# A change to a kernel

A Trainium2 kernel in Tile. Each change is traced through the code before it is run; then its result is given, and at the end why.

## The inputs

From the reference program:

~~~python
D_MODEL = 1024
BATCH = 1
SEQ = 512
DEPTH = 1
CHUNK = 64
Q_BLOCK = 128
PLE_DIM = 256
D_MIX = D_MODEL
D_ATTN = D_MIX // 2
D_CONV = D_MIX - D_ATTN
N_HEADS_A = 4
HEAD_DIM_V = D_ATTN // N_HEADS_A
HEAD_DIM_QK = HEAD_DIM_V // 2
CONV_WIDTH = 3
N_IN_PARTS = 8
D_IN = 4 * D_ATTN + 4 * D_CONV
EPS = 1e-6
SUBLN_EPS = 1e-5
DEPTH_2 = 2
N_A_LAYERS = DEPTH_2 // 2
N_B_LAYERS = DEPTH_2 - N_A_LAYERS
CHUNK_2 = 128
A_WIDTH = 2 * D_MODEL
A_GROUPS = 8
A_GROUP_CH = A_WIDTH // A_GROUPS
HEAD_DIM = 64
N_Q_HEADS = D_MODEL // HEAD_DIM
N_KV_HEADS = 4
Q_PER_KV = N_Q_HEADS // N_KV_HEADS
B_WIDTH = N_Q_HEADS * HEAD_DIM
KV_WIDTH = N_KV_HEADS * HEAD_DIM
WINDOW = 128
BLOCK = 128
_drawn_inputs = setup_inputs
def setup_inputs(seed=0):
    out = dict(first_inputs(seed))
    for name, value in second_inputs(seed + 1).items():
        if name != "x":
            out[name + "_2"] = value
    return out
def setup_inputs(seed=0):
    import zlib
    import numpy as np
    out = dict(_drawn_inputs(seed))
    spreads = {}
    factors = {'lambda_k1': 2.773,
     'lambda_q2': 2.922,
     'subln_gain': 13.305,
     'post_norm_gain': 8.912,
     'ple_norm_gain': 17.183,
     'a_ln_g_2': 17.826,
     'a_ln_b_2': 42.163,
     'a_b_s_2': 4.994,
     'a_pre_g_2': 2.682,
     'a_post_g_2': 4.545,
     'kv_norm_g_2': 3.906,
     'b_sinks_2': 30.096,
     'b_pre_g_2': 4.098,
     'b_post_g_2': 17.644}
    for name, (base, spread) in spreads.items():
        noise = np.random.default_rng([zlib.crc32(name.encode()), seed]).standard_normal(out[name].shape)
        drawn = base * np.exp(spread * noise) if base else spread * noise
        out[name] = __import__('jax').numpy.asarray(drawn.astype(out[name].dtype))
    for name, factor in factors.items():
        out[name] = (out[name] * factor).astype(out[name].dtype)
    return out
~~~

## The kernel

This version passes the check below.

~~~python
import heapq
import math
from contextlib import ExitStack
import concourse.bass as bass
import concourse.tile as tile
from concourse import mybir
from concourse.masks import make_identity
from concourse._compat import with_exitstack
F32 = mybir.dt.float32
F32R = mybir.dt.float32r
AF = mybir.ActivationFunctionType
ALU = mybir.AluOpType
AX = mybir.AxisListType
PSUM = bass.MemoryType.PSUM
P = 128
T = 512
NT = T // P
KD = 8
EPS = 1e-6
SUBLN_EPS = 1e-5
NEG = -1e30
RING = 81
WRAW = 3
WHL = 3
AHEAD_RAW = 5
AHEAD_HL = 2
LAG_S = 2
F_HALF = 6
POOL_NORM = True
POOL_RES = ()
HB_AT = 7
POOL_ST6 = False
DENSE_B = (0, 1, 2, 3, 4, 5, 6, 7, 8, 9, 10, 11, 12, 13, 14, 15)
ORDER_B = tuple((pr, b) for pr in range(2) for b in range(4))
AHEAD_END = 1
H_START = 8000
LAM_AT = 40000
WIDE = ('an', 'n1', 'n3', 'n4', 'n6')
LAT = 130.0
KLATE = 3
BANKS = 7
PACE_A, PACE_B, PACE_LN, PACE_H = 4500, 3500, 8000, 7000
WARM = 10
V_PRE, V_POST, V_PLE, V_APRE, V_APOST, V_KV, V_BPRE = (8 * i for i in range(7))
V_LNG, V_LNB = 56, 72
V_SUB = 88
V_CONV = 89
NVEC = 101
H_NSL, H_ISL, H_QSC = 0, 16, 32
NCST = 40
HALF = (slice(0, 256), slice(256, 512))
SLOPE_A = [2.0 ** (-8 * (h + 1) / 4) for h in range(4)]
SLOPE_B = [2.0 ** (-8.0 * (h + 1) / 16) for h in range(16)]
R_SINK = 0
R_LAM = 16
NROW = 16 + 256
KEPT = [("a_w_out", i) for i in range(8 + 2 * (F_HALF - 4), 16)] + [("w_kv", i) for i in range(4)]
SEQ = (
    [("w_in", i) for i in (0, 1, 2, 3, 4, 5, 8, 9, 10, 11, 6, 7, 12, 13, 14, 15)]
    + [("w_in", 16 + 4 * part + h) for h in range(4) for part in range(4)]
    + [("w_out", i) for i in range(8)]
    + [("w_ple", i) for i in range(2)]
    + [("w_gate", i) for i in range(8)]
    + [("a_w_in", i) for i in range(16)]
    + [("a_w_in", 16 + 16 * z + f) for f in range(16) for z in range(2)]
    + [("a_w_out", i) for i in range(16)]
    + [("w_kv", i) for i in range(4)]
    + [("b_w_in", i) for i in DENSE_B]
    + [("b_w_out", i) for i in (*range(8), *range(8))]
)
KEPT = {i for i, w in enumerate(SEQ) if w in KEPT} | set(range(len(SEQ) - 2, len(SEQ)))
class Flow:
    def __init__(self):
        self.eng = dict(pe=0.0, dve=0.0, act=0.0, pool=0.0, dma=0.0, sp=0.0)
        self.ready = {}
        self.heap, self.conds = [], []
        self.seq = 0
    @property
    def t(self):
        return self.eng["pe"]
    def at(self, aps):
        return max((self.ready.get(a.tensor.name, 0.0) + LAT for a in aps), default=0.0)
    def op(self, engine, cost, out, ins, after=0.0):
        end = max(self.eng[engine], self.at(ins), after) + cost
        self.eng[engine] = end
        for o in out:
            self.ready[o.tensor.name] = end
    def spawn(self, gen):
        self.seq += 1
        self._step(gen, self.seq)
    def _step(self, gen, seq):
        try:
            w = next(gen)
        except StopIteration:
            return
        if callable(w):
            self.conds.append((w, seq, gen))
        else:
            at = self.t + w if isinstance(w, (int, float)) else self.at(w)
            heapq.heappush(self.heap, (at, seq, gen))
    def _poll(self):
        again = True
        while again:
            again = False
            for c in list(self.conds):
                if c[0]():
                    self.conds.remove(c)
                    self._step(c[2], c[1])
                    again = True
    def tick(self):
        while self.heap and self.heap[0][0] <= self.t:
            _, seq, gen = heapq.heappop(self.heap)
            self._step(gen, seq)
        self._poll()
    def until(self, cond):
        self._poll()
        while not cond():
            at, seq, gen = heapq.heappop(self.heap)
            self.eng["pe"] = max(self.t, at)
            self._step(gen, seq)
            self._poll()
    def drain(self):
        self.until(lambda: not self.heap and not self.conds)
@with_exitstack
def block(ctx: ExitStack, tc: tile.TileContext, xT, pT, w_in, w_out, w_ple, w_gate, a_w_in, a_w_out,
          w_kv, b_w_in, b_w_out, vecs, rows, bs_rows, gp_rows, csts, w_sT, tri, tabA, tabB, out):
    nc = tc.nc
    drams = dict(w_in=w_in, w_out=w_out, w_ple=w_ple, w_gate=w_gate, a_w_in=a_w_in, a_w_out=a_w_out,
                 w_kv=w_kv, b_w_in=b_w_in, b_w_out=b_w_out)
    const = ctx.enter_context(tc.tile_pool(name="const", bufs=1))
    ring = ctx.enter_context(tc.tile_pool(name="ring", bufs=RING))
    wraw = ctx.enter_context(tc.tile_pool(name="wraw", bufs=WRAW))
    whl = ctx.enter_context(tc.tile_pool(name="whl", bufs=WHL))
    small = ctx.enter_context(tc.tile_pool(name="small", bufs=6))
    psum = ctx.enter_context(tc.tile_pool(name="psum", bufs=8, space=PSUM))
    F = Flow()
    uid = [0]
    def nm(s):
        uid[0] += 1
        return f"{s}_{uid[0]}"
    def rt(name, dt=F32):
        return ring.tile([P, T], dt, tag="r", name=nm(name))
    def rt2(name):
        return rt(name + "h", F32R), rt(name + "l", F32R)
    live = [0]
    COUNTED = ("kv", "bsc", "btr", "bpv", "ht", "b_w_in")
    def pst(name):
        live[0] += name in COUNTED
        return psum.tile([P, T], F32, tag="ps", name=nm(name))
    def pfree(n=1):
        live[0] -= n
    def banks(n):
        return lambda: live[0] + n <= BANKS
    def sm(name, n):
        return small.tile([P, n], F32, tag=f"s{n}", name=nm(name))
    def size(a):
        return math.prod(a.shape[1:])
    def is_ap(*args):
        return [a for a in args if not isinstance(a, (int, float, type(None)))]
    def act(o, a, func, bias=0.0, scale=1.0, accum_out=None, after=0.0):
        nc.scalar.activation(o, a, func, bias=bias, scale=scale, accum_out=accum_out)
        ex = is_ap(bias, scale, accum_out)
        F.op("act", 80 + 0.84 * size(o) + 93 * len(ex), [o] + is_ap(accum_out), [a] + is_ap(bias, scale), after)
    def stt(o, a, sc, b, op0, op1):
        nc.vector.scalar_tensor_tensor(o, a, sc, b, op0, op1)
        F.op("dve", 70 + 1.04 * size(o) + 65 * len(is_ap(sc)), [o], [a, b] + is_ap(sc))
    def tt(o, a, b, op, after=0.0):
        nc.vector.tensor_tensor(o, a, b, op)
        F.op("dve", 70 + 1.04 * size(o), [o], [a, b], after)
    def ptt(o, a, b, op):
        nc.gpsimd.tensor_tensor(o, a, b, op)
        F.op("pool", 350 + 260 * size(o) if op == ALU.pow else 100 + 2.4 * size(o), [o], [a, b])
    def ts(o, a, s0, s1, op0, op1=None):
        if op1 is None:
            nc.vector.tensor_scalar(o, a, s0, None, op0)
        else:
            nc.vector.tensor_scalar(o, a, s0, s1, op0, op1)
        F.op("dve", 70 + 0.8 * size(o), [o], [a] + is_ap(s0, s1))
    def addmax(o, a, b, s0, mx):
        nc.vector.tensor_tensor_reduce(o, a, b, 1.0, s0, ALU.add, ALU.max, mx)
        F.op("dve", 90 + 1.04 * size(o), [o, mx], [a, b] + is_ap(s0))
    def recip(o, a):
        nc.vector.reciprocal(o, a)
        F.op("dve", 70 + 8 * size(o), [o], [a])
    def vcopy(o, a):
        nc.vector.tensor_copy(o, a)
        F.op("dve", 70 + 0.8 * size(o), [o], [a])
    def dma(q, o, a, kb=256):
        q.dma_start(o, a)
        F.eng["dma"] = max(F.eng["dma"], F.t) + kb * 2.9
        F.ready[o.tensor.name] = F.eng["dma"] + 2000
    def mm(o, a, b, start, stop, cost=None):
        nc.tensor.matmul(o, a, b, start=start, stop=stop)
        F.op("pe", cost or max(107.0, 2 + b.shape[-1] / 2.4), [o], [a, b])
    def mm3(o, a, b, first, last):
        (ah, al), (bh, bl) = a, b
        mm(o, ah, bh, first, False)
        mm(o, ah, bl, False, False)
        mm(o, al, bh, False, last)
    def transpose(o, a):
        nc.tensor.transpose(o, a, ident)
        F.op("pe", 114, [o], [a])
    raws, hls, wpos = {}, {}, [0, 0, 0, 0]
    def wsplit(n):
        raw = raws.pop(n)
        t0 = F.t
        if n in KEPT:
            his, los = [[rt("wk", F32R) for _ in range(2)] for _ in range(2)]
        else:
            hi = whl.tile([P, 1024], F32R, tag="hi", name=nm("whi"))
            lo = whl.tile([P, 1024], F32R, tag="lo", name=nm("wlo"))
            his, los = [[w[:, :512], w[:, 512:]] for w in (hi, lo)]
        for c in range(2):
            r = raw[:, c * 512:(c + 1) * 512]
            act(his[c], r, AF.Copy, after=t0)
            yield [his[c]]
            if wpos[3] < n:
                yield lambda: wpos[3] >= n
            tt(los[c], r, his[c].bitcast(F32), ALU.subtract, after=t0)
        def part(a, n):
            return his[a // 512][:, a % 512:a % 512 + n], los[a // 512][:, a % 512:a % 512 + n]
        hls[n] = part
        wpos[3] = n + 1
        wload(wpos[2] - 1)
    def wload(cur):
        while wpos[0] < min(len(SEQ), cur + AHEAD_RAW + 1) and wpos[3] >= wpos[0] - WRAW + 1:
            name, i = SEQ[wpos[0]]
            raw = wraw.tile([P, 1024], F32, tag="raw", name=nm("raw"))
            raws[wpos[0]] = raw
            if wpos[0] < 3:
                for k in range(2):
                    c = slice(k * 512, k * 512 + 512)
                    dma(nc.sync, raw[:, c], drams[name][i][:, c])
                    dma(nc.sync, x[2 * wpos[0] + k], xT[2 * wpos[0] + k])
                if wpos[0] == 2:
                    for k in (6, 7):
                        dma(nc.sync, x[k], xT[k])
                    for o, a in ((row, rows), (tbA, tabA), (cst, csts), (tbB, tabB)):
                        dma(nc.sync, o, a)
            else:
                dma(nc.sync, raw, drams[name][i], 512)
            wpos[0] += 1
    def wfill(cur):
        wload(cur)
        while wpos[1] < min(len(SEQ), cur + AHEAD_HL + 1 + (AHEAD_END if cur >= len(SEQ) - 6 else 0)):
            wpos[1] += 1
            F.spawn(wsplit(wpos[1] - 1))
    def wget(name, i):
        cur = wpos[2]
        assert SEQ[cur] == (name, i), (SEQ[cur], name, i)
        wfill(cur)
        wpos[2] += 1
        need(hls, cur)
        return hls.pop(cur)
    def need(d, *keys):
        F.until(lambda: all(k in d for k in keys))
        return d[keys[0]]
    def hneed(d, k, half):
        if half is None:
            return need(d, k)
        a = need(d, (k, half))
        return [t[:, HALF[half]] for t in a]
    def fm(name, c0, acts, n=KD, half=None, ws=None):
        if name in COUNTED:
            F.until(lambda: live[0] < 8)
        o = pst(name)
        if half is not None:
            o = o[:, HALF[half]]
        for k in range(n):
            if k % 8 == 0:
                w = ws[k // 8] if ws else wget(name, c0 + k // 8)
            a = hneed(acts, k, half)
            mm3(o, w(k % 8 * P, P), a, k == 0, k == n - 1)
            F.tick()
        return o
    def ko(name, c0, acts, n=KD, half=None):
        os = [pst(name) for _ in range(4)]
        if half is not None:
            os = [o[:, HALF[half]] for o in os]
        for k in range(n):
            if k % 2 == 0:
                w = wget(name, c0 + k // 2)
            a = hneed(acts, k, half)
            for i, (p, q) in enumerate(((0, 0), (0, 1), (1, 0)) if k == 0 else ()):
                for f in range(4):
                    mm(os[f], w(f * P, P)[p], a[q], i == 0, False)
            for f in range(4):
                if k:
                    mm3(os[f], w(k % 2 * 512 + f * P, P), a, False, k == n - 1)
                F.tick()
        return os
    def tm(name, c0, acts):
        os = [pst(name) for _ in range(NT)]
        for k in range(KD):
            if k % 2 == 0:
                w = wget(name, c0 + k // 2)
            a = need(acts, k)
            for t in range(NT):
                q = slice(t * P, (t + 1) * P)
                mm3(os[t], (a[0][:, q], a[1][:, q]), w(k % 2 * 512, 512), k == 0, k == KD - 1)
                F.tick()
        return os
    def gsplit(src, d, key, name, gain=None, dst=None):
        hi, lo = dst or rt2(name)
        if gain is None:
            act(hi, src, AF.Copy)
        else:
            act(hi, src, AF.Copy, scale=gain)
        yield [hi]
        if gain is None:
            tt(lo, src, hi.bitcast(F32), ALU.subtract)
        else:
            stt(lo, src, gain, hi.bitcast(F32), ALU.mult, ALU.subtract)
        if d is not None:
            d[key] = (hi, lo)
    class Stat:
        def __init__(self, n=KD, add2=None):
            self.total = n
            self.add2 = add2 or tt
            self.acc, self.n = [None] * 2, [0] * 2
        def add(self, src, half=None):
            c, hs = (slice(0, T), (0, 1)) if half is None else (HALF[half], (half,))
            sq = rt("sq")
            act(sq[:, c], src if src.shape[-1] == c.stop - c.start else src[:, c], AF.Square)
            yield [sq]
            n = self.n[hs[0]]
            for h in hs:
                self.n[h] += 1
            if n == 0:
                for h in hs:
                    self.acc[h] = sq
            else:
                a = self.acc[hs[0]]
                self.add2(a[:, c], a[:, c], sq[:, c], ALU.add)
    def cols(accs, n, eps, half=None):
        ts_ = range(NT) if half is None else (2 * half, 2 * half + 1)
        o = pst("st")
        for t in ts_:
            mm(o[:, t:t + 1], accs[t // 2][:, t * P:(t + 1) * P], ones, True, True, 214)
        var = sm("var", NT)
        c = slice(ts_[0], ts_[-1] + 1)
        ts(var[:, c], o[:, c], 1.0 / n, eps, ALU.mult, ALU.add)
        r = small.tile([P, NT], F32, tag="rstd", name=nm("rstd"), bufs=4)
        ptt(r[:, c], var[:, c], mhalf[:, c], ALU.pow)
        return r
    def bcast(r, half=None):
        o = pst("bc")
        for t in range(NT) if half is None else (2 * half, 2 * half + 1):
            mm(o[:, t * P:(t + 1) * P], r[:, t:t + 1].to_broadcast([P, P]), ident, True, True, 224)
        return o
    def bcast_wide(r, out):
        rh = small.tile([P, NT], F32R, tag="rh", name=nm("rh"), bufs=2)
        rl = small.tile([P, NT], F32R, tag="rl", name=nm("rl"), bufs=2)
        vcopy(rh, r)
        tt(rl, r, rh.bitcast(F32), ALU.subtract)
        ds = rt2("dg")
        for d, h in zip(ds, (rh, rl)):
            v = d.rearrange("p (t c) -> p t c", c=P)
            ptt(v, ident.unsqueeze(1).to_broadcast([P, NT, P]), h.bitcast(F32).unsqueeze(2).to_broadcast([P, NT, P]),
                ALU.mult)
        yield list(ds)
        o = pst("bc")
        mm(o, onesr, ds[0], True, False)
        mm(o, onesr, ds[1], False, True)
        out.append(o)
    def norm(stat, d, name, n=1024, eps=EPS, copy=True, half=None):
        key = name if half is None else (name, half)
        yield lambda: all(stat.n[h] == stat.total for h in ((0, 1) if half is None else (half,)))
        yield stat.acc if half is None else [stat.acc[half]]
        r = cols(stat.acc, n, eps, half)
        d[name + "c" if half is None else (name + "c", half)] = r
        yield [r]
        if name in WIDE:
            os = []
            yield from bcast_wide(r, os)
            o = os[0]
        else:
            o = bcast(r, half)
        if copy:
            rb = rt(name + "rb")
            act(rb, o, AF.Copy)
            d[key] = rb
        else:
            d[key] = o
    D = {}
    x = [rt("x") for _ in range(KD)]
    vec = const.tile([P, NVEC], F32, name="vec")
    nc.sync.dma_start(vec, vecs)
    row = const.tile([P, NROW], F32, name="row")
    cst = const.tile([P, NCST], F32, name="cst")
    tbA = const.tile([P, T], F32, name="tbA")
    tbB = const.tile([P, 256], F32, name="tbB")
    ident = const.tile([P, P], F32, name="ident")
    make_identity(nc, ident)
    ones = const.tile([P, 1], F32, name="ones")
    nc.vector.memset(ones, 1.0)
    onesq = const.tile([P, P], F32, name="onesq")
    nc.vector.memset(onesq, 1.0)
    onesr = const.tile([P, P], F32R, name="onesr")
    nc.vector.tensor_copy(onesr, onesq)
    mhalf = const.tile([P, 16], F32, name="mhalf")
    nc.vector.memset(mhalf, -0.5)
    def v1(base, j):
        return vec[:, base + j:base + j + 1]
    def half_silu2(ps, rb, name, d, key):
        z = rt(name)
        tt(z, ps, rb, ALU.mult)
        if name == "bz":
            pfree()
        th = rt(name + "t")
        act(th, z, AF.Tanh, scale=0.5)
        yield [th]
        o = rt(name + "s")
        stt(o, th, 1.0, z, ALU.add, ALU.mult)
        d[key] = o
    h1 = {}
    wload(0)
    warm = pst("warm")
    for _ in range(WARM):
        nc.tensor.matmul(warm[:, :P], onesq, onesq, start=True, stop=True)
    st = Stat()
    def first_stat(k):
        yield 1500 * k
        yield from st.add(x[k])
    w = None
    for k in range(KD):
        if k < 2 * WHL:
            if k % 2 == 0:
                w = wsplit(k // 2)
                next(w)
                wpos[1] += 1
        hi, lo = rt2("h1")
        act(hi, x[k], AF.Copy, scale=v1(V_PRE, k))
        if k < 2 * WHL:
            next(w, None)
        stt(lo, x[k], v1(V_PRE, k), hi.bitcast(F32), ALU.mult, ALU.subtract)
        h1[k] = hi, lo
    for k in range(KD):
        F.spawn(first_stat(k))
    F.spawn(norm(st, D, "n1"))
    lambda_init = 0.8 - 0.6 * math.exp(-0.3 * 0)
    nlam = const.tile([P, 1], F32, name="nlam")
    gsub = const.tile([P, 1], F32, name="gsub")
    hg = const.tile([P, KD], F32, name="hg")
    def lam():
        yield LAM_AT
        pr = small.tile([P, 64], F32, tag="lampr", name="lampr", bufs=1)
        ls = sm("ls", 2)
        for i in range(2):
            c = R_LAM + 128 * i
            tt(pr, row[:, c:c + 64], row[:, c + 64:c + 128], ALU.mult)
            nc.vector.tensor_reduce(ls[:, i:i + 1], pr, AX.X, ALU.add)
        le = sm("le", 2)
        act(le, ls, AF.Exp)
        yield [le]
        tt(nlam, le[:, 1:2], le[:, 0:1], ALU.subtract)
        ts(nlam, nlam, lambda_init, None, ALU.subtract)
        ts(gsub, vec[:, V_SUB:V_SUB + 1], 0.5 * (1.0 - lambda_init), None, ALU.mult)
        ts(hg, vec[:, V_PLE:V_PLE + KD], 0.5, None, ALU.mult)
        D["lam"] = True
    F.spawn(lam())
    Q, K, V = {}, {}, {}
    LO, HI = slice(0, 64), slice(64, 128)
    def move(o, a):
        nc.sync.dma_start(o.bitcast(F32), a.bitcast(F32))
        F.eng["dma"] = max(F.eng["dma"], F.t) + 128 * 2.9
        F.eng["sp"] = max(F.eng["sp"], F.at([a]), F.t) + 560
        F.ready[o.tensor.name] = F.eng["sp"] + 2000
    def ev_q2(o, scale, rb, d, key):
        yield lambda: rb in D
        f = rt("ev")
        stt(f, o, scale, D[rb], ALU.mult, ALU.mult)
        pfree()
        got = {}
        yield from gsplit(f, got, 0, "q")
        h, l = got[0]
        yield [l]
        s1 = rt("qs", F32R)
        move(s1[HI], h[HI])
        move(s1[LO], l[HI])
        yield [s1]
        move(h[HI], l[LO])
        d[key] = [h, s1]
    def ev_k2(o, rb, d, key):
        yield lambda: rb in D
        f = rt("ev")
        tt(f, o, D[rb], ALU.mult)
        pfree()
        got = {}
        yield from gsplit(f, got, 0, "k")
        yield [got[0][1]]
        if key == 1:
            yield lambda: KLATE in QB
        second = [rt("kh", F32R), rt("kl", F32R)]
        for a, k in zip(got[0], second):
            move(k[LO], a[HI])
            move(k[HI], a[HI])
        yield second
        for a in got[0]:
            move(a[HI], a[LO])
        d[key] = [list(got[0]), second]
    def ev_q(o, scale, rb, d, key):
        yield lambda: rb in D
        f = rt("ev")
        stt(f, o, scale, D[rb], ALU.mult, ALU.mult)
        st = [rt("qs", F32R) for _ in range(2)]
        act(st[0][LO], f[LO], AF.Copy)
        act(st[1][HI], f[HI], AF.Copy)
        yield st
        tt(st[0][HI], f[LO], st[0][LO].bitcast(F32), ALU.subtract)
        tt(st[1][LO], f[HI], st[1][HI].bitcast(F32), ALU.subtract)
        d[key] = st
    def ev_k(o, rb, d, key):
        yield lambda: rb in D
        f = rt("ev")
        tt(f, o, D[rb], ALU.mult)
        got = []
        for a, b in ((LO, HI), (HI, LO)):
            kh = rt("kh", F32R)
            act(kh[a], f[a], AF.Copy)
            vcopy(kh[b], f[a])
            got.append([kh])
        yield [got[0][0], got[1][0]]
        for i, (a, b) in enumerate(((LO, HI), (HI, LO))):
            kl = rt("kl", F32R)
            for c in (a, b):
                tt(kl[c], f[a], got[i][0][a].bitcast(F32), ALU.subtract)
            got[i].append(kl)
        d[key] = got
    def scores(o, q, k):
        mm(o, q, k[0], True, False)
        mm(o, q, k[1], False, True)
    def ev_rows(o, t, d, key):
        f = rt("ev")
        ts(f, o, D["n1c"][:, t:t + 1], None, ALU.mult)
        yield from gsplit(f, d, key, "v")
    A, MIX, SZA, done = {}, {}, {}, [0] * 4
    def attn_unit(h, b):
        kk = (b + 1) * P
        qs = slice(b * P, (b + 1) * P)
        nmx = sm("nmx", 2)
        ssum = sm("ssum", 2)
        es = []
        for m in range(2):
            o = pst("sc")
            scores(o[:, :kk], Q[h][m][:, qs], [a[:, :kk] for a in K[h][m]])
            es.append(o)
        yield es
        for m in range(2):
            o = es[m]
            es[m] = rt("s")
            addmax(es[m][:, :kk], o[:, :kk], tbA[:, T - kk:], -3e38, nmx[:, m:m + 1])
        neg = sm("neg", 2)
        ts(neg, nmx, -SLOPE_A[h], None, ALU.mult)
        for m in range(2):
            act(es[m][:, :kk], es[m][:, :kk], AF.Exp, bias=neg[:, m:m + 1], scale=SLOPE_A[h],
                accum_out=ssum[:, m:m + 1])
        yield es
        yield lambda: "lam" in D
        rs = sm("rs", 2)
        recip(rs, ssum)
        tt(rs[:, 1:2], rs[:, 1:2], nlam, ALU.mult)
        ts(es[0][:, :kk], es[0][:, :kk], rs[:, 0:1], None, ALU.mult)
        stt(es[0][:, :kk], es[1][:, :kk], rs[:, 1:2], es[0][:, :kk], ALU.mult, ALU.add)
        yield [es[0]]
        if (h, 0) not in A:
            for j in range(NT):
                A[h, j] = rt2("pt")
        o = pst("tr")
        for j in range(b + 1):
            js = slice(j * P, (j + 1) * P)
            transpose(o[:, js], es[0][:, js])
        for j in range(b + 1):
            act(A[h, j][0][:, qs], o[:, j * P:(j + 1) * P], AF.Copy)
        yield [A[h, b][0]]
        for j in range(b + 1):
            tt(A[h, j][1][:, qs], o[:, j * P:(j + 1) * P], A[h, j][0][:, qs].bitcast(F32), ALU.subtract)
        done[h] += 1
        if done[h] == NT:
            yield [A[h, NT - 1][1]]
            yield from attn_pv(h)
    def attn_pv(h):
        yield lambda: all(j in V for j in range(NT))
        yield [a for j in range(NT) for a in V[j]]
        o = pst("pv")
        d = slice(h * P, (h + 1) * P)
        for j in range(NT):
            c = slice(j * P, T)
            ph, pl = A.pop((h, j))
            mm3(o[:, c], [a[:, d] for a in V[j]], (ph[:, c], pl[:, c]), j == 0, j == NT - 1)
        yield [o]
        sq = rt("asq")
        act(sq, o, AF.Square)
        yield [sq]
        r = cols([sq, sq], P, SUBLN_EPS)
        yield [r]
        if "an" in WIDE:
            os = []
            yield from bcast_wide(r, os)
            bc = os[0]
        else:
            bc = bcast(r)
        rb = rt("anrb")
        act(rb, bc, AF.Copy)
        yield [rb]
        at = rt("at")
        stt(at, o, gsub, rb, ALU.mult, ALU.mult)
        yield lambda: h in SZA
        tt(at, at, SZA[h], ALU.mult)
        yield [at]
        yield from gsplit(at, MIX, 3 + h, "ya")
    def attn_master():
        for h in range(4):
            yield lambda: h in Q and h in K
            yield [K[h][1][1], Q[h][1]]
            for b in range(NT):
                F.spawn(attn_unit(h, b))
                yield PACE_A
    C = {}
    def ev_mul(o, rb, key):
        f = rt(key[0])
        tt(f, o, rb, ALU.mult)
        C[key] = f
        return
        yield
    def conv(h, o, rb):
        uf = rt("uf")
        tt(uf, o, rb, ALU.mult)
        g = rt("g")
        ptt(g, C.pop(("c", h)), uf, ALU.mult)
        yield [g]
        cv = rt("cv")
        act(cv, g, AF.Copy, scale=v1(V_CONV, 8 + h))
        yield [cv]
        for i in (1, 2):
            stt(cv[:, i:], g[:, :T - i], v1(V_CONV, 8 - 4 * i + h), cv[:, i:], ALU.mult, ALU.add)
        yield lambda: ("b", h) in C
        b = C.pop(("b", h))
        tt(cv, cv, b, ALU.mult)
        yield lambda: ("z", h) in C
        tt(cv, cv, C.pop(("z", h)), ALU.mult)
        yield [cv]
        yield from gsplit(cv, MIX, h if h < 3 else 7, "yc")
    def ev_b(o, rb, key):
        f = rt("b")
        stt(f, o, 0.5, rb, ALU.mult, ALU.mult)
        C[key] = f
        return
        yield
    os = ko("w_in", 0, h1)
    for h in range(4):
        F.spawn(ev_q(os[h], 64 ** -0.5 / SLOPE_A[h], "n1", Q, h))
    F.spawn(attn_master())
    for h in range(2):
        F.spawn(ev_k(fm("w_in", 4 + h, h1), "n1", K, h))
    for t, o in enumerate(tm("w_in", 8, h1)):
        F.spawn(ev_rows(o, t, V, t))
    for h in range(2, 4):
        F.spawn(ev_k(fm("w_in", 4 + h, h1), "n1", K, h))
    rb1 = need(D, "n1")
    for h in range(4):
        F.spawn(half_silu2(fm("w_in", 12 + h, h1), rb1, "za", SZA, h))
    for h in range(4):
        F.spawn(half_silu2(fm("w_in", 16 + h, h1), rb1, "zc", C, ("z", h)))
        F.spawn(ev_b(fm("w_in", 20 + h, h1), rb1, ("b", h)))
        F.spawn(ev_mul(fm("w_in", 24 + h, h1), rb1, ("c", h)))
        F.spawn(conv(h, fm("w_in", 28 + h, h1), rb1))
    def ev_out(o, ys, st, base, f, half=None):
        c = slice(0, T) if half is None else HALF[half]
        if f not in ys:
            ys[f] = rt("y")
        sq = st.add(o, half)
        w = next(sq)
        act(ys[f][:, c], o, AF.Copy, scale=v1(base, f))
        yield w
        yield from sq
    def residual(res, ys, key, xs, sp, gain, half=None):
        dk = key if half is None else (key, half)
        c = slice(0, T) if half is None else HALF[half]
        yield lambda: dk in D
        yield [D[dk]]
        rb = D[dk][:, c]
        prev = None
        tt(ys[0][:, c], ys[0][:, c], rb, ALU.mult)
        for f in range(KD):
            y = ys[f]
            if f + 1 < KD:
                tt(ys[f + 1][:, c], ys[f + 1][:, c], rb, ALU.mult)
            if f not in xs:
                xs[f] = y
                sp["t", f] = rt2("res")
            o = y
            (ptt if f in POOL_RES else tt)(o[:, c], y[:, c], res[f][:, c], ALU.add)
            hi, lo = sp["t", f]
            act(hi[:, c], o[:, c], AF.Copy, scale=1.0 if gain is None else v1(gain, f))
            if prev is not None:
                res_lo(*prev)
            prev = (o[:, c], hi[:, c], lo[:, c], gain, f, sp, half)
            yield [y]
        yield [prev[1]]
        res_lo(*prev)
    def res_lo(o, hi, lo, gain, f, sp, half):
        if gain is None:
            tt(lo, o, hi.bitcast(F32), ALU.subtract)
        else:
            stt(lo, o, v1(gain, f), hi.bitcast(F32), ALU.mult, ALU.subtract)
        sp[f if half is None else (f, half)] = sp["t", f]
    xr = [rt("xr") for _ in range(KD)]
    for k in range(KD):
        dma(nc.sync, xr[k], xT[k])
    PP = {}
    for k in range(2):
        t = rt("p")
        dma(nc.sync, t, pT[k])
        F.spawn(gsplit(t, PP, k, "p"))
    st, ys = Stat(), {}
    for f, o in enumerate(ko("w_out", 0, MIX)):
        F.spawn(ev_out(o, ys, st, V_POST, f))
    for f in range(4, 8):
        F.spawn(ev_out(fm("w_out", f, MIX), ys, st, V_POST, f))
    F.spawn(norm(st, D, "n2", copy=False))
    X2, G2, E = {}, {}, {}
    F.spawn(residual(xr, ys, "n2", X2, G2, None))
    st_e = Stat()
    def ev_e(o, f):
        e = rt("e")
        act(e, o, AF.Copy)
        E["raw", f] = e
        yield lambda: all(k in G2 for k in range(KD))
        yield 700 * f
        yield from st_e.add(e)
    def e_norm():
        yield from norm(st_e, D, "n3")
        for f in range(KD):
            e = E.pop(("raw", f))
            stt(e, e, hg[:, f:f + 1], D["n3"], ALU.mult, ALU.mult)
            E[f] = e
            yield [e]
    for c in range(2):
        w = wget("w_ple", c)
        for i in range(4):
            o = pst("e")
            for k in range(2):
                mm3(o, w((i * 2 + k) * P, P), need(PP, k), k == 0, k == 1)
                F.tick()
            F.spawn(ev_e(o, c * 4 + i))
    F.spawn(e_norm())
    X3, H2 = {}, {}
    st4 = Stat()
    def ev_gate(o, f):
        th = rt("th")
        act(th, o, AF.Tanh, scale=0.5)
        yield [th]
        yield lambda: f in E
        stt(th, th, 1.0, E.pop(f), ALU.add, ALU.mult)
        y = rt("x3")
        tt(y, th, X2.pop(f), ALU.add)
        X3[f] = y
        yield [y]
        yield from gsplit(y, H2, f, "h2", v1(V_APRE, f))
        yield from st4.add(y)
    for f, o in enumerate(ko("w_gate", 0, G2)):
        F.spawn(ev_gate(o, f))
    for f in range(4, 8):
        F.spawn(ev_gate(fm("w_gate", f, G2), f))
    F.spawn(norm(st4, D, "n4"))
    VR, VN, BN, S = {}, {}, {}, {}
    def ev_gv(o, t, c):
        yield lambda: "n4c" in D
        f = rt("gv")
        act(f, o, AF.Gelu_apprx_tanh, scale=D["n4c"][:, t:t + 1])
        VR[t, c] = f
        yield [f]
        if c == 0:
            BN[t] = small.tile([P, 4, 6], F32, tag="bns", name=nm("bns"), bufs=4)
        nc.vector.bn_stats(BN[t][:, c], f)
        F.op("dve", 600, [BN[t]], [f])
        if c == 3:
            mv = small.tile([P, 2], F32, tag="mv", name=nm("mv"), bufs=4)
            nc.vector.bn_aggr(mv, BN[t])
            F.op("dve", 100, [mv], [BN[t]])
            var = sm("lnv", 1)
            ts(var, mv[:, 1:2], EPS, None, ALU.add)
            r = small.tile([P, 1], F32, tag="lnr", name=nm("lnr"), bufs=4)
            ptt(r, var, mhalf[:, :1], ALU.pow)
            BN["mv", t] = (mv, r)
    def ln(c):
        for t in range(NT):
            yield lambda: ("mv", t) in BN
            mv, r = BN["mv", t]
            f = VR.pop((t, c))
            ts(f, f, mv[:, 0:1], r, ALU.subtract, ALU.mult)
            F.spawn(gsplit(f, VN, (t, c), "vn"))
            yield [f]
    def ln_all():
        for c in range(4):
            yield from ln(c)
            yield PACE_LN
    def spatial_weights():
        wst = [rt("wst"), rt("wst")]
        trit = const.tile([P, P], F32, name="trit")
        dma(nc.sync, trit, tri, 64)
        for i in range(2):
            dma(nc.sync, wst[i], w_sT[i])
        yield wst
        for i in range(2):
            v = wst[i].rearrange("p (g t) -> p g t", t=P)
            tt(v, v, trit.unsqueeze(1).to_broadcast([P, 4, P]), ALU.mult)
        for i in range(4):
            w = rt("ws", F32R)
            v = w.rearrange("p (g s t) -> p g s t", s=2, t=P)
            src = wst[i // 2][:, i % 2 * 256:i % 2 * 256 + 256].rearrange("p (g t) -> p g t", t=P)
            yield [wst[i // 2]]
            yield from gsplit(src, None, None, "ws", None, (v[:, :, 0], v[:, :, 1]))
            S["w", i] = w
        yield [S["w", i] for i in range(4)]
        yield 4000
        for i in range(2):
            o = pst("rs")
            for j in range(2):
                v = S["w", 2 * i + j].rearrange("p (g s t) -> p g s t", s=2, t=P)
                for q in range(2):
                    mm(o[:, HALF[j]].rearrange("p (g t) -> p g t", t=P), onesr, v[:, :, q], q == 0, q == 1)
            b = rt("bs")
            dma(nc.sync, b, bs_rows[i])
            rs = rt("rs")
            yield [o]
            act(rs, o, AF.Copy)
            S["rs", i], S["bs", i] = rs, b
    F.spawn(spatial_weights())
    for c in range(4):
        for t, o in enumerate(tm("a_w_in", 4 * c, H2)):
            F.spawn(ev_gv(o, t, c))
    F.spawn(ln_all())
    rb4 = need(D, "n4")
    Y2, UZ = {}, {}
    def ev_u(o, f):
        u = rt("gu")
        tt(u, o, rb4, ALU.mult)
        act(u, u, AF.Gelu_apprx_tanh)
        UZ["u", f] = u
        return
        yield
    def ev_z(o, f):
        yield from half_silu2(o, rb4, "gz", UZ, ("z", f))
        u = UZ.pop(("u", f))
        stt(u, u, 0.5, UZ.pop(("z", f)), ALU.mult, ALU.mult)
        UZ[f] = u
    def spatial(f):
        g, c = f // 2, f // 4
        cs = slice((f % 4) * P, (f % 4 + 1) * P)
        gs = slice((g % 4) * P, (g % 4 + 1) * P)
        for t in range(NT):
            need(VN, (t, c))
        need(S, ("w", g // 2), ("rs", g // 4))
        w = S["w", g // 2][:, g % 2 * 256:g % 2 * 256 + 256]
        os = [pst("sp") for _ in range(2)]
        for t in range(NT):
            o = os[t // 2][:, HALF[t % 2]]
            mm(o, VN[t, c][0][:, cs], w, True, False)
            mm(o, VN[t, c][1][:, cs], w, False, True)
            F.tick()
        F.spawn(ev_sp(os, f, g, gs))
    def ev_sp(os, f, g, gs):
        b2 = small.tile([P, P], F32, tag="b2", name=nm("b2"), bufs=2)
        stt(b2, S["rs", g // 4][:, gs], v1(V_LNB, f), S["bs", g // 4][:, gs], ALU.mult, ALU.add)
        s = rt("sp")
        yield [os[0]]
        for i in range(2):
            sv = s[:, HALF[i]].rearrange("p (n t) -> p n t", t=P)
            ov = os[i].rearrange("p (n s t) -> p n s t", s=2, t=P)
            stt(sv, ov[:, :, 1], v1(V_LNG, f), b2.unsqueeze(1).to_broadcast([P, 2, P]), ALU.mult, ALU.add)
            stt(sv, ov[:, :, 0], v1(V_LNG, f), sv, ALU.mult, ALU.add)
        yield lambda: f in UZ
        tt(s, s, UZ.pop(f), ALU.mult)
        yield [s]
        yield from gsplit(s, Y2, f, "y2")
    for f in range(16):
        F.spawn(ev_u(fm("a_w_in", 16 + f, H2), f))
        F.spawn(ev_z(fm("a_w_in", 32 + f, H2), f))
        if f >= LAG_S:
            spatial(f - LAG_S)
    for f in range(16 - LAG_S, 16):
        spatial(f)
    st, ys = Stat(), {}
    for f, o in enumerate(ko("a_w_out", 0, Y2, 16)):
        F.spawn(ev_out(o, ys, st, V_APOST, f))
    HH, HK, HB = {}, {}, {}
    YH = {}
    for k in range(16):
        need(Y2, k)
        YH[k, 0] = YH[k, 1] = Y2[k]
    for f in range(4, F_HALF):
        F.spawn(ev_out(fm("a_w_out", 8 + 2 * (f - 4), Y2, 16), ys, st, V_APOST, f))
    ws = {}
    for half in range(2):
        for f in range(F_HALF, 8):
            for i in range(2):
                if half == 0:
                    ws[f, i] = wget("a_w_out", 8 + 2 * (f - 4) + i)
            F.spawn(ev_out(fm("a_w_out", 0, YH, 16, half, [ws[f, 0], ws[f, 1]]), ys, st, V_APOST, f, half))
        F.spawn(norm(st, D, "n5", copy=False, half=half))
        F.spawn(residual(X3, ys, "n5", HH, HK, V_KV, half))
    st6 = Stat(add2=ptt if POOL_ST6 else None)
    def h_b():
        for f in range(KD):
            yield lambda: (HB_AT, 1) in HK and (f, 1) in HK
            F.spawn(gsplit(HH[f], HB, f, "hb", v1(V_BPRE, f)))
        yield lambda: all(f in HB for f in range(KD))
        for f in range(KD):
            F.spawn(st6.add(HH[f]))
    F.spawn(h_b())
    ok = [pst("kv") for _ in range(4)]
    for half in range(2):
        hs = HALF[half]
        for k in range(KD):
            if k % 2 == 0 and half == 0:
                ws[k // 2] = wget("w_kv", k // 2)
            w = ws[k // 2]
            a = hneed(HK, k, half)
            c = k % 2 * 512
            for i in range(2):
                mm3(ok[i][:, hs], w(c + i * P, P), a, k == 0, k == KD - 1)
                F.tick()
            for t in range(2):
                q = slice(t * P, (t + 1) * P)
                mm3(ok[2 + t][:, hs], (a[0][:, q], a[1][:, q]), w(c + 256, 256), k == 0, k == KD - 1)
                F.tick()
    F.spawn(norm(st6, D, "n6"))
    KS, VZ, QB, SZB, YB, TB = {}, {}, {}, {}, {}, {}
    def ev_v(o, t):
        yield lambda: "n6" in D
        f = rt("vf")
        ts(f[:, :256], o, D["n6c"][:, t:t + 1], None, ALU.mult)
        if t > 1:
            pfree()
        v = rt("vz", F32R)
        fv = f[:, :256].rearrange("p (a s d) -> p a s d", s=2, d=64)
        def half(lo):
            w = v.rearrange("p (a q d) -> p a q d", a=2, d=64)
            return w[:, :, 1:3] if lo else w[:, :, 0::3]
        act(half(0), fv, AF.Copy)
        yield [v]
        tt(half(1), fv, half(0).bitcast(F32), ALU.subtract)
        VZ[t] = v
    for i in range(2):
        F.spawn(ev_k2(ok[i], "n6", KS, i))
    for t in range(NT):
        F.spawn(ev_v(ok[2 + t % 2][:, HALF[t // 2]], t))
    sinkp = const.tile([P, 16], F32, name="sinkp")
    tt(sinkp, row[:, R_SINK:R_SINK + 16], cst[:, H_ISL:H_ISL + 16], ALU.mult)
    PO = {}
    def swa_unit(pr, b, s):
        nb = 1 if b == 0 else 2
        kw = nb * P
        ksl = slice((b + 1) * P - kw, (b + 1) * P)
        bq = slice(b * P, (b + 1) * P)
        h0 = 8 * pr + 4 * s
        mx = sm("bmx", 4)
        sums = sm("bsum", 4)
        yield banks(2)
        os = [pst("bsc"), pst("bsc")]
        oo = [os[i // 2][:, (i % 2) * 256:(i % 2) * 256 + kw] for i in range(4)]
        for i in range(4):
            scores(oo[i], QB[4 * pr + i][s][:, bq], [a[:, ksl] for a in KS[pr][s]])
        yield os
        es = [rt("be"), rt("be")]
        ev = [es[i // 2][:, (i % 2) * 256:(i % 2) * 256 + kw] for i in range(4)]
        for i in range(4):
            addmax(ev[i], oo[i], tbB[:, 256 - kw:], sinkp[:, h0 + i:h0 + i + 1], mx[:, i:i + 1])
        pfree(2)
        neg = sm("bneg", 4)
        tt(neg, mx, cst[:, H_NSL + h0:H_NSL + h0 + 4], ALU.mult)
        for i in range(4):
            act(ev[i], ev[i], AF.Exp, bias=neg[:, i:i + 1], scale=SLOPE_B[h0 + i], accum_out=sums[:, i:i + 1])
        dn = sm("bdn", 4)
        tt(dn, neg, row[:, R_SINK + h0:R_SINK + h0 + 4], ALU.add)
        act(dn, dn, AF.Exp)
        yield [dn]
        tt(dn, dn, sums, ALU.add)
        rd = sm("brd", 4)
        recip(rd, dn)
        for i in range(4):
            if i < 2:
                nc.gpsimd.tensor_scalar(ev[i], ev[i], rd[:, i:i + 1], None, ALU.mult)
                F.op("pool", 450 + 2.37 * size(ev[i]), [ev[i]], [ev[i], rd])
        yield [rd]
        for i in range(2, 4):
            act(ev[i], ev[i], AF.Copy, scale=rd[:, i:i + 1])
        yield es
        hd = 2 * pr + s
        pts = []
        for kb in range(nb):
            yield banks(1)
            o = pst("btr")
            for i in range(4):
                transpose(o[:, i * P:(i + 1) * P], ev[i][:, kb * P:(kb + 1) * P])
            pts.append({})
            yield from gsplit(o, pts[-1], 0, "bp")
            pfree()
        yield [a for p in pts for a in p[0]]
        yield lambda: all(b - nb + 1 + kb in VZ for kb in range(nb))
        yield banks(1)
        o = pst("bpv")
        for kb in range(nb):
            v = VZ[b - nb + 1 + kb][:, hd * P:(hd + 1) * P]
            for j in range(2):
                mm(o, v, pts[kb][0][j], kb == j == 0, kb == nb - 1 and j == 1)
        own, other = (LO, HI) if s == 0 else (HI, LO)
        yield [o]
        c = rt("pc")
        act(c[own], o[other], AF.Copy)
        yield [c]
        if (pr, b) not in PO:
            PO[pr, b] = [rt("y4"), 0]
        y = PO[pr, b][0]
        tt(y[own], o[own], c[own], ALU.add)
        pfree()
        PO[pr, b][1] += 1
        if PO[pr, b][1] == 2:
            yield lambda: all(4 * pr + i in SZB for i in range(4))
            yield [y, SZB[4 * pr + 3]]
            for i in range(4):
                yi = y[:, i * P:(i + 1) * P]
                stt(yi, yi, 0.5, SZB[4 * pr + i][:, bq], ALU.mult, ALU.mult)
            got = {}
            yield from gsplit(y, got, 0, "yb")
            for i in range(4):
                YB[4 * pr + i, b] = [a[:, i * P:(i + 1) * P] for a in got[0]]
    def swa_master():
        for pr, b in ORDER_B:
            yield lambda: pr in KS and all(4 * pr + i in QB for i in range(4))
            yield [q for i in range(4) for q in QB[4 * pr + i]] + [k for ks in KS[pr] for k in ks]
            for s in range(2):
                F.spawn(swa_unit(pr, b, s))
                yield PACE_B
    gpost = [rt("gp") for _ in range(2)]
    for j in range(2):
        dma(nc.sync, gpost[j], gp_rows[j])
    HT = {}
    def h_tokens():
        yield H_START
        for t in range(NT):
            for j in range(2):
                yield PACE_H
                yield banks(1)
                o = pst("ht")
                for f in range(4):
                    transpose(o[:, f * P:(f + 1) * P], HH[4 * j + f][:, t * P:(t + 1) * P])
                HT[t, j] = rt("ht")
                yield [o]
                act(HT[t, j], o, AF.Copy)
                pfree()
    F.spawn(swa_master())
    for n, i in enumerate(DENSE_B):
        if n == 8:
            F.spawn(h_tokens())
        o = fm("b_w_in", i, HB)
        if i < 8:
            F.spawn(ev_q2(o, cst[:, H_QSC + i:H_QSC + i + 1], "n6", QB, i))
        else:
            F.spawn(half_silu2(o, need(D, "n6"), "bz", SZB, i - 8))
    Y, SS = {}, {}
    def ev_last(o, t, j):
        if t not in SS:
            SS[t] = sm("ss", 2)
        sq, y = rt("sq"), rt("y")
        act(sq, o, AF.Square, accum_out=SS[t][:, j:j + 1])
        Y[t, j] = y
        if j == 0:
            tt(y, o, gpost[j], ALU.mult)
            yield [SS[t]]
            ts(SS[t][:, :1], SS[t][:, :1], 1.0 / 1024, EPS, ALU.mult, ALU.add)
            return
        var = sm("var1", 1)
        stt(var, SS[t][:, 1:], 1.0 / 1024, SS[t][:, :1], ALU.mult, ALU.add)
        r = small.tile([P, 1], F32, tag="rstd1", name=nm("rstd"), bufs=4)
        ptt(r, var, mhalf[:, :1], ALU.pow)
        tt(y, o, gpost[j], ALU.mult)
        yield [r]
        for j in (1, 0):
            stt(Y[t, j], Y[t, j], r, HT[t, j], ALU.mult, ALU.add)
            nc.sync.dma_start(out[t][:, j * 512:j * 512 + 512], Y[t, j])
    def last(o, t, k, w):
        mm3(o, need(YB, (k, t)), w(k % 2 * 512, 512), k == 0, k == KD - 1)
        F.tick()
    for half in range(2):
        for j in range(2):
            os = [pst("b_w_out") for _ in range(2)]
            ws = []
            for k in range(KD):
                if k % 2 == 0:
                    ws.append(wget("b_w_out", 4 * j + k // 2))
                for t in range(2 if not half or not j or k < 4 else 1):
                    last(os[t], 2 * half + t, k, ws[k // 2])
            F.spawn(ev_last(os[0], 2 * half, j))
            if half and j:
                for k in range(4, KD):
                    last(os[1], 3, k, ws[k // 2])
            F.spawn(ev_last(os[1], 2 * half + 1, j))
    F.drain()
_ORDER = ["xT", "pT", "w_in", "w_out", "w_ple", "w_gate", "a_w_in", "a_w_out", "w_kv", "b_w_in", "b_w_out",
          "vecs", "rows", "bs_rows", "gp_rows", "csts", "w_sT", "tri", "tabA", "tabB"]
def _layout(i):
    import numpy as np
    def fm(w):
        k, f = w.shape
        return w.reshape(k // 1024, 8, P, f // P, P).transpose(3, 0, 2, 1, 4).reshape(-1, P, 1024)
    def tm(w):
        k, f = w.shape
        return w.reshape(k // 256, 2, P, f // 512, 512).transpose(3, 0, 2, 1, 4).reshape(-1, P, 1024)
    def half(w):
        return np.concatenate([tm(w[:, :512]), fm(w[:, 512:])])
    a = {}
    a["xT"] = i["x"][0].T.reshape(8, P, T)
    a["pT"] = i["p"][0, 0].T.reshape(2, P, T)
    w = i["w_in"][0]
    q, k, v, za, b, c, u, zc = (w[:, 512 * j:512 * j + 512] for j in range(8))
    a["w_in"] = np.concatenate([tm(q), fm(k), tm(v), fm(za), fm(zc), fm(b), fm(c), fm(u)])
    a["w_out"] = half(i["w_out"][0].reshape(8, P, 1024)[[4, 5, 6, 0, 1, 2, 3, 7]].reshape(1024, 1024))
    w = i["w_ple_proj"][0]
    a["w_ple"] = w.reshape(2, P, 2, 4, P).transpose(2, 1, 3, 0, 4).reshape(2, P, 1024)
    a["w_gate"] = half(i["w_ple_gate"][0])
    w = i["a_w_in_2"][0]
    a["a_w_in"] = np.concatenate([tm(w[:, 2048:4096]), fm(w[:, :2048]), fm(w[:, 4096:])])
    a["a_w_out"] = half(i["a_w_out_2"][0])
    a["w_kv"] = tm(np.concatenate([i["w_k_2"], i["w_v_2"]], axis=1))
    heads = [8 * p + 4 * s + j for p in range(2) for j in range(4) for s in range(2)]
    cols = np.concatenate([np.arange(64 * h, 64 * h + 64) for h in heads])
    w = i["b_w_in_2"][0]
    a["b_w_in"] = np.concatenate([fm(w[:, :1024][:, cols]), fm(w[:, 1024:][:, cols])])
    w = i["b_w_out_2"][0][cols]
    a["b_w_out"] = tm(w)
    feat = [i[n].reshape(-1, P).T for n in ("pre_norm_gain", "post_norm_gain", "ple_norm_gain", "a_pre_g_2",
                                            "a_post_g_2", "kv_norm_g_2", "b_pre_g_2",
                                            "a_ln_g_2", "a_ln_b_2", "subln_gain", "conv_w")]
    a["vecs"] = np.concatenate(feat, axis=1)
    lam = [i[n].reshape(-1) for n in ("lambda_q1", "lambda_k1", "lambda_q2", "lambda_k2")]
    r = np.concatenate([i["b_sinks_2"].reshape(-1)] + lam)
    a["rows"] = np.broadcast_to(r, (P, NROW))
    a["bs_rows"] = np.broadcast_to(i["a_b_s_2"].reshape(2, 1, 512), (2, P, 512))
    a["gp_rows"] = np.broadcast_to(i["b_post_g_2"].reshape(2, 1, 512), (2, P, 512))
    a["w_sT"] = i["a_w_s_2"][0].transpose(2, 0, 1).reshape(P, 2, 512).transpose(1, 0, 2)
    f32 = np.float32
    s, t = np.arange(P)[:, None], np.arange(P)[None]
    a["tri"] = (t >= s).astype(f32)
    r, c = np.arange(P)[:, None], np.arange(T)[None]
    d = np.abs(r - (c - 384)).astype(f32)
    ok = (c - 384) // 64 <= r // 64
    a["tabA"] = np.where(ok, -d, f32(NEG)).astype(f32)
    c = np.arange(256)[None]
    d = (128 + r - c).astype(f32)
    a["tabB"] = np.where((d >= 0) & (d < 128), -d, f32(NEG)).astype(f32)
    sl = np.array(SLOPE_B, f32)
    qsc = np.array([[64 ** -0.5 / SLOPE_B[8 * (t // 4) + 4 * (p // 64) + t % 4] for t in range(8)] for p in range(P)])
    a["csts"] = np.concatenate([np.tile(-sl, (P, 1)), np.tile((1 / sl.astype(np.float64)), (P, 1)), qsc], axis=1).astype(f32)
    return {n: np.ascontiguousarray(a[n]) for n in _ORDER}
def build(shapes):
    import concourse.bacc as bacc
    nc = bacc.Bacc("TRN2", target_bir_lowering=False, num_devices=1)
    args = [nc.dram_tensor(f"in_{n}", shapes[n], F32, kind="ExternalInput").ap() for n in _ORDER]
    o = nc.dram_tensor("out_0", (NT, P, 1024), F32, kind="ExternalOutput").ap()
    with tile.TileContext(nc) as tc, tc.manual_schedule():
        block(tc, *args, o)
    return nc
def kernel(**inputs):
    import numpy as np
    from concourse.bass_utils import run_bass_kernel_spmd
    a = _layout({n: np.asarray(v) for n, v in inputs.items()})
    nc = build({n: v.shape for n, v in a.items()})
    r = run_bass_kernel_spmd(nc, [{f"in_{n}": v for n, v in a.items()}], core_ids=[0])
    got = np.asarray(r.results[0]["out_0"])
    return got.reshape(1, T, 1024)
~~~

## The check

Each version is built for the chip and then run in the instruction-level simulator with its race detector on. The run must end, and the outputs must be finite and agree with the reference within bounds. A version can fail by a data race, a semaphore race, a deadlock, NaN or inf, wrong values, a read of memory that it has not written, or a refusal by the build. The simulator fills memory that was never written with NaN and refuses most reads of bytes that still belong to an earlier tile. Tile gives a tile its slot at its first write; tiles of one tag take their slots in the order in which the code first writes them, while other ready work may be reordered; a deadlock over slots is found when the kernel is built.

## Change 1, to the kernel above

~~~diff
--- before.py
+++ after.py
@@ -1009,7 +1009,8 @@
         own, other = (LO, HI) if s == 0 else (HI, LO)
         yield [o]
         c = rt("pc")
-        act(c[own], o[other], AF.Copy)
+        nc.gpsimd.tensor_copy(c[own], o[other])
+        F.op("pool", 1200, [c], [o])
         yield [c]
         if (pr, b) not in PO:
             PO[pr, b] = [rt("y4"), 0]
~~~

### Trace

1. The diff has one hunk, inside `swa_unit`. `act(c[own], o[other], AF.Copy)`, a ScalarE activation plus its `F.op` bookkeeping, becomes `nc.gpsimd.tensor_copy(c[own], o[other])` with `F.op("pool", 1200, [c], [o])`. It touches `c` (ring tile, tag "r", [128, 512] F32, 64 partitions of it) and `o` (the `bpv` tile). No tag, pool size, semaphore or index expression changes.

2. Which memory holds `o`? The nearest assignment above is `o = pst("bpv")`, after `yield banks(1)`. `pst` returns `psum.tile([P, T], F32, tag="ps", ...)`, and `psum` is made with `space=PSUM`. The shape is 128 x 512 fp32, 2048 bytes per partition, one whole bank. Between that assignment and the copy, `o` is written only by `mm(o, v, pts[kb][0][j], ...)`. For b = 0, nb = 1, there are two matmuls, start on kb = j = 0 and stop on j = 1. For b = 1 to 3, nb = 2, there are four, start on the first and stop on the last. So `o[other]` is a PSUM source in every unit.

3. Which engine executes the new instruction? `nc.gpsimd.tensor_copy` names GpSimd explicitly; it is not an engine-agnostic op that could be routed to ScalarE or VectorE. Could the slice be a view of something in SBUF? `own, other = (LO, HI) if s == 0 else (HI, LO)` gives slice(64, 128) for s = 0 and slice(0, 64) for s = 1, both applied to the same PSUM tile. No SBUF copy intervenes. The Trainium skill's page on PSUM states that GpSimd can neither read nor write PSUM, and that a GpSimd op with a PSUM operand fails the back end's verifier. The suspicion stays open as a fault: the source operand is illegal for its engine.

4. Does the passing code already contain a GpSimd op on PSUM, which would contradict this? The `ptt` calls: in `cols`, `var` and `mhalf` are SBUF, with `var` filled by `ts` from PSUM on VectorE first. In `bcast_wide`, the operands are `ident`, `rh`, `rl` and `ds`, all SBUF. In `conv`, `C.pop(("c", h))` and `uf` are ring tiles, both evacuated by `tt` on VectorE. `ev_gv` and `ev_last` use small tiles. The direct `nc.gpsimd.tensor_scalar(ev[i], ev[i], rd[:, i:i + 1], ...)` works on `be` ring tiles. `POOL_RES` is empty and `POOL_ST6` is False. Every existing Pool op thus stays in SBUF; the changed line is the only one with a PSUM operand.

5. Is the line reached while the program is traced? `F.spawn(swa_master())` runs, and `ORDER_B` has 8 pairs with two values of s each, 16 units. The first is pr = 0, b = 0, s = 0: it copies `o[64:128]` to `c[0:64]`. A middle one, pr = 1, b = 0, s = 1, copies `o[0:64]` to `c[64:128]`. The last is pr = 1, b = 3, s = 1. `F.drain()` and the `need(YB, (k, t))` calls force all units through this line. No condition skips it.

6. The destination: `c[own]` is written by the new copy, and `tt(y[own], o[own], c[own], ALU.add)` reads the same 64 partitions. Coverage is unchanged, with no unwritten bytes. The partition shift of 64 lies between an input half and an output half; each Q7 core owns sixteen partitions for ordinary compute, so a copy from partitions 64-127 to 0-63 is a further question of the engine. The Trainium skill does not say whether a shifted start is handled, but the illegal source is settled without it.

7. Bookkeeping: `F.op("pool", 1200, [c], [o])` uses the existing key "pool" and `.tensor.name` of both tiles, as `F.op` expects of lists. Only the emission order could move. `yield [c]` then waits on the modelled time. The bank counter is untouched, since `pfree()` still follows the `tt`. The ScalarE neighbours lose one instruction: before it stands the `gsplit` activation that fills `bp`, whose results the matmuls wait for through tile tracking. No wait was attached to the removed line by hand.

8. Ordering: Tile records the Pool read of `o` against the PE writes and against the next owner of the bank, so neither a race nor a stale slot comes first. If the instruction were let through, the data would be unobtainable by GpSimd, but that case sits behind the operand check.

9. Weighing: one fault, certain on every schedule and met at the first `swa_unit`, is a GpSimd copy whose source is a PSUM bank. Operand legality is examined before any simulated value exists, so the forecast is a refusal by the build rather than wrong numbers or NaN.

Verdict before the run: the build refuses it (chance of passing: 2 in 100).

### Result

The version was refused by the build.

~~~text
ValueError: I-7102 (InstTensorCopy): ins[0], tensor 'bpv_1436_7072', is in PSUM, which the Pool engine (nc.gpsimd) cannot read or write, and the compiler refuses it. Issue this instruction on nc.vector or nc.scalar, or give it a tensor in SBUF
  line 274, in fm: F.tick()
  line 113, in tick: self._step(gen, seq)
  line 93, in _step: w = next(gen)
  line 1012, in swa_unit: nc.gpsimd.tensor_copy(c[own], o[other])
~~~

## Trying a fix

Step 3 found it: the message's ins[0], tensor 'bpv_1436_7072', is `o` from `pst("bpv")`, and its line 1012 is the Pool copy. The Pool copy needs an SBUF source; VectorE can stage `o[other]` in the idle half `c[other]`, without another ring slot.

~~~diff
--- before.py
+++ after.py
@@ -1010,6 +1010,7 @@
         yield [o]
         c = rt("pc")
-        nc.gpsimd.tensor_copy(c[own], o[other])
-        F.op("pool", 1200, [c], [o])
+        vcopy(c[other], o[other])
+        nc.gpsimd.tensor_copy(c[own], c[other])
+        F.op("pool", 1200, [c], [c])
         yield [c]
         if (pr, b) not in PO:
~~~

VectorE may read PSUM, and it writes every byte of `c[other]` that Pool then reads. Pool's operands are both in SBUF, and its first use of this slot follows the VectorE write. The halves do not overlap. The remaining risks are the copy between partition halves on Pool and a shifted emission order: `c` and the bank stay live longer by the model, against 81 ring slots and 8 banks. A pass is more likely than not. Chance of passing: 73 in 100.

The patched version passed the check.

The pass confirms that the Pool copy is accepted once its source is in SBUF, with the shift between partition halves; the patched version was not run on a chip. The patch cures the fault and keeps the Pool copy. It gives up the single-copy form: VectorE gains an evacuation per unit. A direct `vcopy(c[own], o[other])` would be shorter, but would drop the Pool part; it was not run.

## Why change 1 failed

The deciding rule is that GpSimd can neither read nor write PSUM; the message and the Trainium skill's page on PSUM agree on it. Before the change, the copy was protected by its engine: ScalarE may read PSUM, so `act` could take `o[other]` straight from the bank. The refusal comes while the program is built, before any timing, slot or ordering question arises.

On a chip. The build refuses this version, so no program exists and nothing reaches a chip.

The trace in hindsight. Steps 2 and 3 decide the case and hold: step 2 places `o` in a PSUM bank, and step 3 applies the rule to the explicit `nc.gpsimd` call. The result also bears out step 9, which expects the operand check before any simulated value.

The refused version left the 64-partition shift of step 6 untested. The patched version keeps that shift with an SBUF source and passes. In a Pool compute instruction the Q7 cores are counted from the start partition of the operand, so step 6's sixteen partitions for each core are to be counted from there.

Step 8's Pool read of the bank never came to be scheduled, and in the patched version VectorE reads the bank in that place. Step 4's list of Pool calls leaves out the body of `make_identity`, which is not printed.

To carry over. When an instruction is moved from ScalarE or VectorE to `nc.gpsimd`, whether a copy or not, trace each operand back to the pool that allocates it; a source or destination in PSUM makes the build refuse it.
